# A change to a kernel

A Trainium2 kernel in raw Bass. Each change is traced through the code before it is run; then its result is given, and at the end why.

## The inputs

From the reference program:

~~~python
D_MODEL = 1024
BATCH = 1
SEQ = 256
DEPTH = 2
GRID_W = 64
CTX_LEN = 256
EPS = 1e-6
NEG_INF = -1e30
ROPE_THETA = 10000.0
Q_BLOCK = 128
DA_HEADS = 4
DA_HEAD_DIM = 64
DA_QK_WIDTH = DA_HEADS * 2 * DA_HEAD_DIM
DA_V_WIDTH = DA_HEADS * 2 * DA_HEAD_DIM
ROPE_AXIS = DA_HEAD_DIM // 2
ROPE_HALF = ROPE_AXIS // 2
SG_CHUNK = 128
SG_GROUPS = 4
SG_WIDTH = 512
SG_GROUP_DIM = SG_WIDTH // SG_GROUPS
NA_HEADS = 8
NA_HEAD_DIM = 64
NA_WIDTH = NA_HEADS * NA_HEAD_DIM
NA_ROWS_MAX = 8
NA_COLS = 16
N_BRANCH = 3
BRANCH_WIDTH = 512
OFF_KA = 0
OFF_VA = OFF_KA + DA_QK_WIDTH
OFF_KC = OFF_VA + DA_V_WIDTH
OFF_VC = OFF_KC + NA_WIDTH
KV_COLS = OFF_VC + NA_WIDTH
OFF_QA = KV_COLS
OFF_QC = OFF_QA + DA_QK_WIDTH
OFF_ZB = OFF_QC + NA_WIDTH
OFF_GATE = OFF_ZB + 2 * SG_WIDTH
IN_COLS = OFF_GATE + N_BRANCH * D_MODEL
N_GROUPS = 4
EXPERTS_PER_GROUP = 8
N_EXPERTS = N_GROUPS * EXPERTS_PER_GROUP
TOP_K = 2
D_EXPERT = 512
MOE_BLOCK = 128
DEPTH_2 = 1
BRANCH_WIDTH_2 = D_MODEL // 2
def setup_inputs(seed=0):
    out = dict(first_inputs(seed))
    for name, value in second_inputs(seed + 1).items():
        if name != "x":
            out[name + "_2"] = value
    return out
def setup_inputs(seed=0):
    import zlib
    import numpy as np
    out = dict(_drawn_inputs(seed))
    spreads = {}
    factors = {'g_norm_mix': 3.59,
     'da_lambda': 3.603,
     'da_subln_g': 14.854,
     'sg_ln_g': 5.183,
     'sg_ln_b': 7.244,
     'sg_b': 5.221,
     'na_rpb': 8.0,
     'moe_b_group': 29.186,
     'moe_b_router': 18.612,
     'b_alpha_2': 2.969,
     'gla_norm_g_2': 6.129,
     'b_gate_2': 8.0,
     'post_mix_g_2': 3.427,
     'pre_ffn_g_2': 3.37,
     'post_ffn_g_2': 17.386,
     'ff_conv_b_2': 4.956,
     'g_norm_ffn': 4.681}
    for name, (base, spread) in spreads.items():
        noise = np.random.default_rng([zlib.crc32(name.encode()), seed]).standard_normal(out[name].shape)
        drawn = base * np.exp(spread * noise) if base else spread * noise
        out[name] = jnp.asarray(drawn.astype(out[name].dtype))
    for name, factor in factors.items():
        out[name] = (out[name] * factor).astype(out[name].dtype)
    return out
~~~

## The kernel

This version passes the check below. Parts that the changes do not touch are left out, as marked.

~~~python
import math
from contextlib import ExitStack, contextmanager
import numpy as np
import concourse.bass as bass
from concourse import mybir
F32 = mybir.dt.float32
I32 = mybir.dt.int32
ALU = mybir.AluOpType
ACT = mybir.ActivationFunctionType
X = mybir.AxisListType.X
P = 128
D = 1024
KD = D // P
SEQ, CTX = 256, 256
NT = (SEQ + CTX) // P
DEPTH = 2
# ... lines 17 to 21 left out
N_EXP, N_GRP, PER_GRP = 32, 4, 8
D_EXP = 512
CAP = P // 2
COLS = 512
# ... lines 26 to 29 left out
N_BLK = (SEQ + CTX) // CAP
HALF = D // 2
# ... lines 32 to 35 left out
GLA_HEADS, GLA_CHUNK, GLA_RANK, GLA_TAU = 4, 16, 16, 16.0
# ... lines 37 to 42 left out
def shape_constants():
# ... lines 44 to 65 left out
    put("iota", np.tile(np.arange(N_EXP), (P, 1)))
# ... lines 67 to 104 left out
        self.sem = ctx.enter_context(nc.semaphore(name))
# ... lines 106 to 117 left out
        for o, which, base, per in self.counted:
# ... lines 119 to 139 left out
ADA_BLOCKS = COLS // P
# ... lines 141 to 191 left out
    at, loads, before = {}, [0] * (NSLOT + HOMES), {}
    latest = [None] * (NSLOT + HOMES)
    for c, s in ring_order():
        before[c], latest[s] = latest[s], c
# ... lines 196 to 207 left out
def emit(nc, ctx, t, out):
# ... lines 209 to 212 left out
    def further(l):
        return 2 * tiles(l) * P // (CAP + 1)
# ... lines 215 to 235 left out
    table = sb("table", [P, N_BLK * N_EXP], I32)
    token_of = sb("token_of", [P, N_BLK * N_EXP], I32)
    further_list = sb("further_list", [1, DEPTH, 2 * further(0) + 1], I32)
    def C(name):
        a, n = CONST_AT[name]
        return const[:, a:a + n]
# ... lines 242 to 244 left out
    ident, ones = C("ident"), C("ones")
# ... lines 246 to 309 left out
    dil_mask = branches[:, 3584:5120].rearrange("p (d t n) -> p d t n", d=3, t=2)
# ... lines 311 to 321 left out
    pos_i = work[:, 0:256].bitcast(I32)
# ... lines 323 to 352 left out
    r_area, r_logits, r_gexp, r_e2 = [], [], [], []
    for l in range(DEPTH):
# ... lines 355 to 362 left out
        n_more = further(l)
        at = 1504
        for name, n in (("blocks", N_EXP), ("upto", N_EXP), ("gap", n_more * N_EXP), ("hot", n_more * N_EXP),
                        ("val", n_more * N_EXP)):
            r["x_" + name] = rt[0:1, at:at + n]
# ... lines 368 to 371 left out
        r_area.append(r)
# ... lines 373 to 376 left out
    S = [Bank(nc, ctx, f"score_bank{i}") for i in range(2)]
# ... lines 378 to 411 left out
    token_done = count("token_done")
# ... lines 413 to 416 left out
    y_in = [sem(f"y_in{tile}") for tile in range(NT)]
    final_g_in = sem("final_g_in")
    block2_in = [sem(f"block2_in{i}") for i in (0, 2)]
# ... lines 420 to 432 left out
    dve_step = count("dve_step")
    out_stored = sem("out_stored")
    names = ("list", "weights", "rows", "pe", "act", "dve", "index", "gate", "sent", "passed")
    xb = [{n: sem(f"further_{n}{l}") for n in names} for l in range(DEPTH)]
    mark = {}
# ... lines 438 to 453 left out
    def further_blocks(eng, l):
        eng.wait_ge(xb[l]["list"], 1)
        n = eng.value_load(r_area[l]["x_list"][:, 0:1], min_val=0, max_val=further(l))
        with eng.Fori(0, further(l)) as j:
# ... lines 458 to 461 left out
    def _(pe):
# ... lines 463 to 480 left out
        def spread_rows():
            banks = [A[(n + 1) % 2] for n in range(6)]
            for n in range(4):
                b, (st, half) = banks[n], divmod(n, 2)
                pe.wait_ge(b.free, b.fills)
                for k in range(4):
                    mm = pe.matmul(b.t[:, k * P:(k + 1) * P], cond[:, 4 * half + k, st:st + 1].to_broadcast([P, P]), ident,
# ... lines 488 to 496 left out
        def turn_ada_part(j, evacuated):
            pe.wait_ge(*evacuated)
            b = V[0]
            for q in range(j * ADA_BLOCKS, (j + 1) * ADA_BLOCKS):
                mm = pe.matmul(b.t[:, 2 * q:2 * q + 2], ada_parts[:, q * P:(q + 1) * P], C("add_parts"), start=True, stop=True)
# ... lines 502 to 569 left out
        def last_sum(l, tile):
# ... lines 571 to 573 left out
            for g in range(2):
                rows = slice(g * CAP, (g + 1) * CAP)
                pe.matmul(V[g].t[:, :], placedT[rows, tile, :], last_y[rows, :], start=True, stop=True)\
# ... lines 577 to 848 left out
        def route(l):
# ... lines 850 to 856 left out
            sums = r_area[l]["w2"].rearrange("p t e -> p (t e)")
            pe.matmul(b.t[:, 0:nt * N_EXP], C("earlier"), pick, start=True, stop=False)
# ... lines 859 to 935 left out
        def experts(l):
# ... lines 937 to 947 left out
            with further_blocks(pe, l) as j:
                s = xb[l]
                emptied(*A, *S, *V)
                pe.wait_ge(s["rows"], 16 * j + 16)
# ... lines 952 to 966 left out
            mark["last_gate", l], mark["moe_end", l], mark["last_read", l] = at_bank(S[1]), at_bank(V[3]), let_go(V[3])
# ... lines 968 to 1029 left out
        def linear_attention_in():
            pe.wait_ge(block2_in[0], 16 * 5)
# ... lines 1032 to 1113 left out
        def linear_attention_spread():
            pe.wait_ge(pow_out.sem, o2r_power)
            for half in range(2):
                b = V[half]
                pe.wait_ge(b.free, b.fills)
                for q in range(4):
                    mm = pe.matmul(b.t[:, q * P:(q + 1) * P], o2r[:, 4 * half + q:4 * half + q + 1].to_broadcast([P, P]), ident,
# ... lines 1121 to 1261 left out
    def _(act):
# ... lines 1263 to 1548 left out
        def linear_attention_in():
# ... lines 1550 to 1556 left out
            nc.scalar.activation(cos2, cos_in, ACT.Sin, bias=C("half_pi")).then_inc(rope_table.sem, rope_table.up())
# ... lines 1558 to 1656 left out
    def _(dve):
        def step(ins):
            ins.then_inc(dve_step.sem, dve_step.up())
            dve.wait_ge(dve_step.sem, dve_step.n)
# ... lines 1661 to 1668 left out
        def gated_sum(l, i, d, gate):
# ... lines 1670 to 1674 left out
            STT(out=acc if i == 0 else gate[:, 0:n], in0=gate[:, 0:n], scalar=1.0, in1=b.t[:, 0:n], op0=ALU.add,
# ... lines 1676 to 1679 left out
        TT, TS, STT = nc.vector.tensor_tensor, nc.vector.tensor_scalar, nc.vector.scalar_tensor_tensor
# ... lines 1681 to 1689 left out
        def setup_scalars():
            dve.wait_ge(lam_exp.sem, 1)
            for l in range(DEPTH):
                init = 0.8 - 0.6 * math.exp(-0.3 * l)
                step(STT(out=neglam[:, l:l + 1], in0=lam_s[:, l, 1:2], scalar=init, in1=lam_s[:, l, 0:1],
# ... lines 1695 to 1697 left out
        def modulation(l):
# ... lines 1699 to 1702 left out
            shift, scale = [mod_cols[:, 0, KD * i:KD * (i + 1)].unsqueeze(2).to_broadcast([P, KD, 2]) for i in range(2)]
            step(TT(mod_a[:, :, :], both[:, 1], scale, ALU.add))
            STT(out=mod_a[:, :, :], in0=mod_a[:, :, :], scalar=1.0,
                in1=col("g1", l).unsqueeze(2).to_broadcast([P, KD, 2]), op0=ALU.add, op1=ALU.mult)
# ... lines 1707 to 1730 left out
        def second_scale(l):
# ... lines 1732 to 1734 left out
            STT(out=sc2, in0=sc2, scalar=1.0, in1=mod_cols[:, l, 6 * KD:].unsqueeze(1).to_broadcast([P, ns, KD]),
                op0=ALU.add, op1=ALU.mult).then_inc(mod_done.sem, mod_done.up())
            if l < DEPTH - 1:
                STT(out=mod_a[:, :, :], in0=mod_a[:, :, :], scalar=1.0,
                    in1=col("g1", l + 1).unsqueeze(2).to_broadcast([P, KD, 2]), op0=ALU.add, op1=ALU.mult)\
# ... lines 1740 to 1750 left out
        def projections(l):
# ... lines 1752 to 1761 left out
            def gated(tile):
# ... lines 1763 to 1765 left out
                for g in range(4):
                    c = slice(g * P, (g + 1) * P)
                    ins = STT(out=yb[:, tile, c], in0=b.t[:, c], scalar=col("sg_b", l)[:, g:g + 1],
                              in1=u_sb[:, tile % 2, c], op0=ALU.add, op1=ALU.mult)
                ins.then_inc(b.free, b.read())
            blocks = [(c, q) for c in late_chunks(l) for q in range(ADA_BLOCKS)]
            def ada_blocks(n):
                for c, q in blocks[:n]:
                    ada_block(c, q, streams(l))
                del blocks[:n]
# ... lines 1776 to 1818 left out
            wide = [P, 4, SEQ]
            for x, turned_ in ((kaT[:, :, 0:SEQ], turned_k), (qaT[:, :, 0:SEQ], turned_q)):
                TT(turned_, turned_, C("sin_axial").unsqueeze(1).to_broadcast(wide), ALU.mult)
                step(TT(x, x, C("cos_axial").unsqueeze(1).to_broadcast(wide), ALU.mult))
                TT(x, x, turned_, ALU.add).then_inc(rope_done.sem, rope_done.up())
            ada_blocks(len(blocks))
# ... lines 1825 to 1829 left out
        def differential(l):
# ... lines 1831 to 1835 left out
            def mixed(i):
# ... lines 1837 to 1846 left out
                STT(out=mix[:, i % 2, 0:n], in0=probs[:, i % 2, 0, 0:n], scalar=inv_sum[:, q:q + 1], in1=p1,
                    op0=ALU.mult, op1=ALU.add).then_inc(mix_done.sem, mix_done.up())
            def normed(tile):
# ... lines 1850 to 1858 left out
                TT(o4, o4, head_r.unsqueeze(2).to_broadcast([P, 4, P]), ALU.mult).then_inc(o_done.sem, o_done.up())
# ... lines 1860 to 1920 left out
        def mix_out(l, tile, c):
# ... lines 1922 to 1925 left out
            STT(out=q, in0=b.t[:, :], scalar=0.5, in1=gt1b[:, tile // 2, half], op0=ALU.mult, op1=ALU.mult)\
# ... lines 1927 to 1929 left out
        def second_norm(tile):
# ... lines 1931 to 1934 left out
            power(STT(out=r, in0=sq_b[:, tile:tile + 1], scalar=1.0 / D, in1=r, op0=ALU.mult, op1=ALU.add))
            for c in range(2):
                half = slice(c * COLS, (c + 1) * COLS)
                step(STT(out=xn2[:, tile, half], in0=h[:, tile, half], scalar=r, in1=a2b[:, s, half],
# ... lines 1939 to 1948 left out
        def route(l):
# ... lines 1950 to 1961 left out
            iota = C("iota").unsqueeze(1).to_broadcast([P, nt, N_EXP])
            iota4 = C("iota")[:, 0:N_GRP].unsqueeze(1).to_broadcast([P, nt, N_GRP])
            b = V[0]
            dve.wait_ge(b.full, b.reads + 1)
            TT(logits, b.t[:, 0:nt * 36].rearrange("p (t n) -> p t n", t=nt), rb[:, l, :].unsqueeze(1).to_broadcast([P, nt, 36]),
               ALU.add).then_inc(b.free, b.read())
            dve.wait_ge(b.free, b.reads)
            def first_max(v, io, n, r):
                mx, ne, cand, idx, hot = r
                wide = [P, nt, n]
                step(nc.vector.tensor_reduce(mx, v, X, ALU.max))
                step(TT(ne, v, mx.to_broadcast(wide), ALU.not_equal))
                step(STT(out=cand, in0=ne, scalar=64.0, in1=io, op0=ALU.mult, op1=ALU.add))
                step(nc.vector.tensor_reduce(idx, cand, X, ALU.min))
                step(TT(hot, io, idx.to_broadcast(wide), ALU.is_equal))
            r = r_area[l]
            grp, exps = logits[:, :, 0:N_GRP], logits[:, :, N_GRP:]
            first_max(grp, iota4, N_GRP, (r["gmax"], r["g1"], r["g2"], r["gidx"], r["ghot"]))
            TT(r_gexp[l], grp, r["gmax"].to_broadcast([P, nt, N_GRP]), ALU.subtract)\
                .then_inc(route_exp_in.sem, route_exp_in.up())
            hot8 = r["ghot"].unsqueeze(3).to_broadcast([P, nt, N_GRP, PER_GRP])
            e4 = exps.rearrange("p t (g e) -> p t g e", g=N_GRP)
            s4 = r["sel"].rearrange("p t (g e) -> p t g e", g=N_GRP)
            step(TT(s4, e4, hot8, ALU.mult))
            step(TS(r["ghot"], r["ghot"], 1.0, -NEG, ALU.subtract, ALU.mult))
            step(TT(s4, s4, hot8, ALU.add))
            first_max(r["sel"], iota, N_EXP, (r["m1"], r["w1"], r["w2"], r["i1"], r["hot1"]))
            step(STT(out=r["sel"], in0=r["hot1"], scalar=2 * NEG, in1=r["sel"], op0=ALU.mult, op1=ALU.add))
            first_max(r["sel"], iota, N_EXP, (r["m2"], r["w1"], r["w2"], r["i2"], r["hot2"]))
            TT(pick, r["hot1"], r["hot2"], ALU.add).then_inc(picked.sem, picked.up())
            dve.wait_ge(picked.sem, picked.n)
            sums = r["w2"]
            ins = nc.vector.tensor_copy(sums[:, 0], pick[:, 0])
            for tile in range(1, nt):
                step(ins)
                ins = TT(sums[:, tile], sums[:, tile - 1], pick[:, tile], ALU.add)
            ins.then_inc(picked.sem, picked.up())
            TT(r_e2[l], r["m2"], r["m1"], ALU.subtract).then_inc(route_exp_in.sem, route_exp_in.up())
            dve.wait_ge(route_exp_out.sem, 2 * (l + 1))
            step(nc.vector.tensor_reduce(r["gsum"], r_gexp[l], X, ALU.add))
            step(TS(r["den"], r_e2[l], 1.0, None, ALU.add))
            step(TT(r["den"], r["den"], r["gsum"], ALU.mult))
            step(nc.vector.reciprocal(weight[:, 0:nt, 0:1], r["den"]))
            step(TT(weight[:, 0:nt, 1:2], weight[:, 0:nt, 0:1], r_e2[l], ALU.mult))
            b = V[1]
            dve.wait_ge(b.full, b.reads + 1)
            rank = b.t[:, 0:nt * N_EXP].rearrange("p (t e) -> p t e", t=nt)
            for k, hot in ((0, r["hot1"]), (1, r["hot2"])):
                step(TT(r["w1"], hot, rank, ALU.mult))
                step(nc.vector.tensor_reduce(r["pos"][:, :, k:k + 1], r["w1"], X, ALU.add))
            nc.vector.tensor_copy(r["cnt"], b.t[:, NT * N_EXP:(NT + 1) * N_EXP]).then_inc(b.free, b.read())
            pos, blk = r["pos"], r["blk"]
            flat = "p t k -> p (t k)"
            wide = [P, 2 * nt, N_BLK - 1]
            reached = r["w2"].rearrange(flat)[:, 0:2 * nt * (N_BLK - 1)].rearrange("p (q n) -> p q n", n=N_BLK - 1)
            step(STT(out=reached, in0=pos.rearrange(flat).unsqueeze(2).to_broadcast(wide), scalar=1.0 / CAP,
                     in1=C("iota")[:, 1:N_BLK].unsqueeze(1).to_broadcast(wide), op0=ALU.mult, op1=ALU.is_ge))
            step(nc.vector.tensor_reduce(blk.rearrange(flat), reached, X, ALU.add))
            step(STT(out=pos, in0=blk, scalar=float(-CAP), in1=pos, op0=ALU.mult, op1=ALU.add))
            for k, idx in ((0, r["i1"]), (1, r["i2"])):
                step(STT(out=blk[:, :, k:k + 1], in0=blk[:, :, k:k + 1], scalar=float(N_EXP), in1=idx, op0=ALU.mult, op1=ALU.add))
            key, first = r["w1"][:, :, 0:2], r["w1"][:, :, 2:3]
            wide = [P, nt, CAP]
            step(STT(out=key, in0=blk, scalar=float(CAP), in1=pos, op0=ALU.mult, op1=ALU.add))
            step(nc.vector.tensor_reduce(first, key, X, ALU.min))
            TT(hot_first[:, 0:nt, :], C("places")[:, 0:CAP].unsqueeze(1).to_broadcast(wide), first.to_broadcast(wide),
               ALU.is_equal).then_inc(first_hot.sem, first_hot.up())
            halves = C("places")[:, 0:CAP].unsqueeze(1).to_broadcast([P, 2, CAP])
            for tile in range(nt):
                for k in range(2):
                    q = 2 * tile + k
                    TS(hot_slot[:, q, :].rearrange("p (h n) -> p h n", h=2), halves, pos[:, tile, k:k + 1], None, ALU.is_equal)
                    TS(hot_place[:, q, :], C("places"), blk[:, tile, k:k + 1], C("half_row")[:, q:q + 1], ALU.is_equal, ALU.mult)\
                        .then_inc(hot_done.sem, hot_done.up())
            b = V[2]
            dve.wait_ge(b.full, b.reads + 1)
            TS(table[:, :], b.t[:, 0:N_BLK * N_EXP], float(NOLIMIT), None, ALU.add).then_inc(b.free, b.read())
            dve.wait_ge(b.free, b.reads)
            step(TS(token_of[:, :], table[:, :], 2, None, ALU.arith_shift_right))
# ... lines 2041 to 2054 stand in the diff
                step(STT(out=blocks, in0=cnt, scalar=float(k * CAP + 1), in1=blocks, op0=ALU.is_ge, op1=ALU.add))
            step(nc.vector.tensor_tensor_scan(upto, ones[0:1, 0:N_EXP], blocks, 0.0, ALU.mult, ALU.add))
# ... lines 2057 to 2069 stand in the diff
            nc.vector.tensor_copy(r["x_list"][:, 1:], r["x_pair"]).then_inc(xb[l]["list"], 1)
        def expert(b):
            dve.wait_ge(V[b].full, V[b].reads + 1)
            dve.wait_ge(S[b].free, S[b].see())
            TT(hid[:, b, :], silu_s[:, b, :], V[b].t[:, 0:D_HALF], ALU.mult).then_inc(V[b].free, V[b].read())
        def last_places(l):
            nt, r = tiles(l), r_area[l]
            pos, blk = r["pos"], r["blk"]
            chosen, at, w, slot = [r["w1"][:, :, a:b] for a, b in ((0, 2), (2, 4), (4, 5), (5, 6))]
            step(TS(chosen, blk, float(N_EXP - 1), None, ALU.is_equal))
            step(STT(out=at, in0=pos, scalar=1.0, in1=chosen, op0=ALU.add, op1=ALU.mult))
            step(TT(chosen, chosen, weight[:, 0:nt, :], ALU.mult))
            step(nc.vector.tensor_reduce(w, chosen, X, ALU.add))
            step(nc.vector.tensor_reduce(slot, at, X, ALU.add))
            step(TS(slot, slot, 1.0, None, ALU.subtract))
            halves = C("places")[:, 0:CAP].unsqueeze(1).to_broadcast([P, 2, CAP])
            for tile in range(nt):
                ins = TS(placed[:, tile, :].rearrange("p (h n) -> p h n", h=2), halves, slot[:, tile, :], w[:, tile, :],
                         ALU.is_equal, ALU.mult)
            ins.then_inc(place_done.sem, place_done.up())
        def gates(l):
            for g in range(2):
                rows, half = slice(g * CAP, (g + 1) * CAP), slice(g * HALF, (g + 1) * HALF)
                ins = nc.vector.tensor_copy(gt2_halves[rows, 0, :], gt2b[rows, 0, half])
# ... lines 2094 to 2099 stand in the diff
            if streams(l) == 1:
                return gt2_halves[:, 0, :], None
# ... lines 2102 to 2109 stand in the diff
                for q in range(MOE_AHEAD):
                    expert(q % 2)
                    e = MOE_AHEAD * i + q
                    if streams(l) == 2:
                        dve.wait_ge(V[2 + (q - 1) % 2].free, V[2 + (q - 1) % 2].reads)
                    gate, ins = row_gates(l, slice(e, e + 1) if isinstance(i, int) else bass.ds(e, 1))
                    if ins is not None:
                        step(ins)
                    if i is last and q == MOE_AHEAD - 1:
                        dve.wait_ge(V[3].full, V[3].reads + 1)
                        TT(last_y, V[3].t[:, :], gate, ALU.mult).then_inc(V[3].free, V[3].read())
                        break
                    before = (N_EXP // 2 - q % 2) * l
                    n = before + q // 2 + MOE_AHEAD // 2 * i
                    if not isinstance(n, int) or n > before:
                        dve.wait_ge(scattered[q % 2], 16 * n)
# ... lines 2126 to 2131 stand in the diff
            turns = Turns(*[(b, "reads", half) for b in V], (S[0], "seen", half), (S[1], "seen", half),
                          (dve_step, "n", MOE_AHEAD if streams(l) == 2 else 0))
            with dve.Fori(1, last) as i:
                turns.turn(i - 1)
                turn(i)
            turns.done(last - 1)
            with further_blocks(dve, l) as j:
                s, r = xb[l], r_area[l]
                c = dve.value_load(r["x_list"][:, bass.ds(2 * j + 2, 1)], min_val=0, max_val=N_BLK * N_EXP - 1)
                dve.wait_ge(scattered[0], 16 * (N_EXP // 2 * l + MOE_AHEAD // 2 * last))
                nc.vector.tensor_copy(r["x_ids"][:, 0:1], token_of[:, bass.ds(c, 1)])
                nc.vector.tensor_copy(r["x_ids"][:, 1:2], table[:, bass.ds(c, 1)]).then_inc(s["index"], 1)
                dve.wait_ge(s["act"], 3 * j + 2)
                TT(hid[:, 0, :], silu_s[:, 0, :], V[0].t[:, 0:D_HALF], ALU.mult).then_inc(s["dve"], 1)
                gate, ins = row_gates(l, bass.ds(c, 1))
                if ins is not None:
                    ins.then_inc(s["gate"], 1)
                    dve.wait_ge(s["gate"], j + 1)
                dve.wait_ge(s["pe"], 4 * j + 4)
                TT(y_sb[:, 0, :], V[2].t[:, :], gate, ALU.mult).then_inc(s["dve"], 1)
                dve.wait_ge(s["sent"], 16 * j + 16)
                dve.sem_inc(s["passed"], 1)
            turn(last)
        def combine(l, tile):
            y = y_tile[tile].rearrange("p (k n) -> p k n", k=2)
            dve.wait_ge(y_in[tile], 16 * (l + 1))
            for k in range(2):
                step(STT(out=h[:, tile, :], in0=y[:, k, :], scalar=weight[:, tile, k:k + 1], in1=h[:, tile, :],
                         op0=ALU.mult, op1=ALU.add))
            for g in range(2):
                half = slice(g * COLS, (g + 1) * COLS)
                dve.wait_ge(V[g].full, V[g].reads + 1)
                TT(h[:, tile, half], h[:, tile, half], V[g].t[:, :], ALU.add).then_inc(V[g].free, V[g].read())
        def added_mean(tile):
            r = rstd[:, tile:tile + 1]
            dve.wait_ge(sq_done.sem, sq_done.take("dve"))
            step(TS(r, sq[:, tile:tile + 1], 1.0 / D, EPS, ALU.mult, ALU.add))
            dve.wait_ge(sq_done.sem, sq_done.take("dve"))
            power(STT(out=r, in0=sq_b[:, tile:tile + 1], scalar=1.0 / D, in1=r, op0=ALU.mult, op1=ALU.add))
        def root_mean(t0=0, t1=2):
            dve.wait_ge(sq_done.sem, sq_done.take("dve", t1 - t0))
            power(TS(rstd[:, t0:t1], sq[:, t0:t1], 1.0 / D, EPS, ALU.mult, ALU.add))
        def second_in():
            for tile in range(2):
                r = rstd[:, tile:tile + 1]
                combine(DEPTH - 1, tile)
                added_mean(tile)
                dve.wait_ge(final_g_in, 16)
                STT(out=h[:, tile, :], in0=h[:, tile, :], scalar=r, in1=final_g, op0=ALU.mult, op1=ALU.mult)\
                    .then_inc(final_done.sem, final_done.up())
                root_mean(tile, tile + 1)
                TS(x2first[:, tile, :], h[:, tile, :], r, None, ALU.mult).then_inc(xhat_done.sem, xhat_done.up())
                b = V[2 + tile]
                dve.wait_ge(b.full, b.reads + 1)
                for j in range(4):
                    f = 4 + j
                    ins = TS(x2T[:, f, tile * P:(tile + 1) * P], b.t[:, j * P:(j + 1) * P], col("pre_mix_g")[:, f:f + 1], None,
                             ALU.mult)
                ins.then_inc(b.free, b.read())
        def rope_tables():
            part1, part2 = 6.28125, 0.0019350051879882812
            part3 = 2 * math.pi - part1 - part2
            magic = 1.5 * 2.0 ** 23
            dve.wait_ge(block2_in[0], 16 * 5)
            nc.vector.memset(conv_in[:, :, 0:2], 0.0)
            step(nc.vector.tensor_copy(ang, pos_i))
            step(TS(ang, ang, C("inv_freq"), None, ALU.mult))
            step(TS(turns_of, ang, 1 / (2 * math.pi), magic, ALU.mult, ALU.add))
            step(TS(turns_of, turns_of, magic, None, ALU.subtract))
            step(STT(out=sin_in, in0=turns_of, scalar=-part1, in1=ang, op0=ALU.mult, op1=ALU.add))
            step(STT(out=sin_in, in0=turns_of, scalar=-part2, in1=sin_in, op0=ALU.mult, op1=ALU.add))
            step(STT(out=sin_in, in0=turns_of, scalar=-part3, in1=sin_in, op0=ALU.mult, op1=ALU.add))
            step(TS(sin_in, sin_in, 3.1415925, -3.1415925, ALU.min, ALU.max))
            STT(out=cos_in, in0=sin_in, scalar=-1.0, in1=sin_in, op0=ALU.mult, op1=ALU.min)\
                .then_inc(rope_in.sem, rope_in.up())
        def forget_gates():
# ... lines 2208 to 2213 left out
            STT(out=kinT, in0=log_a, scalar=-1.0, in1=log_a, op0=ALU.mult, op1=ALU.min)\
                .then_inc(alow_exp_in.sem, alow_exp_in.up())
            dve.wait_ge(alow_exp_out.sem, 2)
            step(STT(out=log_a, in0=log_a, scalar=0.0, in1=kinT, op0=ALU.min, op1=ALU.subtract))
            for f in range(2):
                ins = nc.vector.tensor_tensor_scan(kinT[:, f, :], C("carry"), log_a[:, f, :], 0.0, ALU.mult, ALU.add)
            ins.then_inc(decay_in.sem, decay_in.up())
            dve.wait_ge(decay_in.sem, 1)
            wide = [P, 2 * SEQ // GLA_CHUNK, GLA_CHUNK]
            lc, la, gap = [v.rearrange("p f n -> p (f n)").rearrange("p (c n) -> p c n", n=GLA_CHUNK)
                           for v in (kinT, log_a, end_gap)]
            mid = GLA_CHUNK // 2 - 1
            step(TT(la, lc, lc[:, :, mid:mid + 1].to_broadcast(wide), ALU.subtract))
            TS(log_a, log_a, 80.0 * GLA_TAU, -80.0 * GLA_TAU, ALU.min, ALU.max).then_inc(decay_in.sem, decay_in.up())
            TT(gap, lc, lc[:, :, GLA_CHUNK - 1:].to_broadcast(wide), ALU.subtract).then_inc(decay_in.sem, decay_in.up())
# ... lines 2229 to 2237 left out
        def short_conv():
# ... lines 2239 to 2251 left out
            for k in range(1, 3):
                for f in range(4):
                    ins = STT(out=y[:, f, :], in0=conv_in[:, f, k:k + SEQ], scalar=taps[:, 4 * k + f:4 * k + f + 1],
# ... lines 2255 to 2262 left out
        def linear_attention():
            by_parity = scoreT.rearrange("p t (f m) n -> p m t f n", m=2)
            for m in range(2):
                b = V[m]
                dve.wait_ge(b.full, b.reads + 1)
                TT(by_parity[:, m], b.t[:, :].rearrange("p (t f n) -> p t f n", t=2, f=2),
                   C("chunk_causal").unsqueeze(1).unsqueeze(1).to_broadcast([P, 2, 2, P]), ALU.mult).then_inc(b.free, b.read())
# ... lines 2270 to 2273 left out
            for tile in range(2):
                if tile:
                    dve.wait_ge(*mark["v_chunk", tile - 1])
                for c in range(P // GLA_CHUNK):
                    TS(v_chunk[:, c, :], gv[:, tile, :], C("of_chunk")[:, c:c + 1], None, ALU.mult)\
                        .then_inc(v_chunk_done.sem, v_chunk_done.up())
                for half in range(2):
                    for f in range(2):
                        b = V[2 * half + f]
                        dve.wait_ge(b.full, b.reads + 1)
                        for c in range(4):
# ... lines 2285 to 2288 left out
                            else:
                                ins = STT(out=state[f][:, n, :], in0=state[f][:, n - 1, :], scalar=decay[:, f, n:n + 1],
# ... lines 2291 to 2295 left out
        def rope2(parts):
            for x, i in parts:
# ... lines 2298 to 2302 left out
                wide = [P, 4, SEQ]
                TT(turned_, turned_, sin2.unsqueeze(1).to_broadcast(wide), ALU.mult)
                step(TT(v, v, cos2.unsqueeze(1).to_broadcast(wide), ALU.mult))
# ... lines 2306 to 2321 left out
        def linear_attention_norm():
            for half in range(2):
# ... lines 2324 to 2326 left out
                STT(out=o, in0=o, scalar=col("gla_norm_g"), in1=b.t[:, :], op0=ALU.mult, op1=ALU.mult)\
# ... lines 2328 to 2331 left out
        def dilated():
            items = [(tile, hd) for tile in range(2) for hd in range(4)]
            scale = P ** -0.5
            def scored(i):
# ... lines 2336 to 2338 left out
                for g in range(0, 3, per):
# ... lines 2340 to 2342 left out
                    STT(out=d_sc[:, i % 2, g * n:(g + m) * n].rearrange("p (g n) -> p g n", g=m),
                        in0=b.t[:, 0:m * n].rearrange("p (g n) -> p g n", g=m), scalar=scale,
                        in1=dil_mask[:, g:g + m, tile, 0:n], op0=ALU.mult, op1=ALU.add).then_inc(b.free, b.read())
# ... lines 2346 to 2361 left out
        def square_sum(tile, q, between):
            r = rstd[:, q:q + 1]
            dve.wait_ge(sq_done.sem, sq_done.take("dve"))
            between(0)
            step(TS(r, sq[:, tile:tile + 1], 1.0 / D, EPS, ALU.mult, ALU.add))
            dve.wait_ge(sq_done.sem, sq_done.take("dve"))
            STT(out=r, in0=sq_b[:, tile:tile + 1], scalar=1.0 / D, in1=r, op0=ALU.mult, op1=ALU.add)\
                .then_inc(pow_in.sem, pow_in.up())
            between(1)
            dve.wait_ge(pow_out.sem, pow_in.n)
        def add_normed(tile, banks, gain, scale):
            def weighed(c):
                STT(out=y2[:, tile, c * 512:(c + 1) * 512], in0=banks[c].t[:, :], scalar=scale,
# ... lines 2375 to 2378 left out
            for c in range(2):
                half = slice(c * 512, (c + 1) * 512)
                STT(out=h[:, tile, half], in0=y2[:, tile, half], scalar=rstd[:, tile:tile + 1], in1=h[:, tile, half],
# ... lines 2382 to 2388 left out
        def feed_forward():
# ... lines 2390 to 2393 left out
            with dve.Fori(0, UP_CHUNKS) as i:
                turns.turn(i)
                for f in range(2):
# ... lines 2397 to 2401 left out
                    step(STT(out=y, in0=gate_in[:, f, 1:SEQ + 1], scalar=tap(1), in1=y, op0=ALU.mult, op1=ALU.add))
                    STT(out=y, in0=gate_in[:, f, 2:SEQ + 2], scalar=tap(2), in1=y, op0=ALU.mult, op1=ALU.add)\
# ... lines 2404 to 2437 left out
        dve.wait_ge(block2_in[1], 32)
# ... lines 2439 to 2443 left out
    def _(pool):
        def power(out_, in_):
            pool.wait_ge(pow_in.sem, pow_out.n + 1)
            nc.gpsimd.tensor_tensor(out_, in_, C("minus_half")[:, 0:in_.shape[1]], ALU.pow)\
# ... lines 2448 to 2450 left out
        def rows(l):
            if l == 0:
                pool.dma_start(sgw[:, :, :], t["sg_w"][l]).then_inc(rows_in[l], 16)
                return
            pool.wait_ge(*mark["last_read", l - 1])
            pool.wait_ge(y_in[1], 16 * l)
            modulation_columns()
            pool.dma_start(cond_rows[:, 0:streams(l), :], t["cond_rows"][0:streams(l), :].unsqueeze(0)
                           .to_broadcast([P, streams(l), D])).then_inc(cond_in, 16)
            pool.dma_start(sgw[:, :, :], t["sg_w"][l]).then_inc(rows_in[l], 16)
            pool.dma_start(ln_rows[:, 0, :], t["sg_ln_g"][l:l + 1, :].to_broadcast([P, 512])).then_inc(rows_in[l], 16)
            pool.dma_start(ln_rows[:, 1, :], t["sg_ln_b"][l:l + 1, :].to_broadcast([P, 512])).then_inc(rows_in[l], 16)
        def second_modulation(l):
            pool.wait_ge(*mark["attended", l])
            pool.wait_ge(modrow_stored, 16 * (l + 1))
            for dst, kind in ((gt1b, 0), (sh2b, 1), (a2b, 2), (gt2b, 3)):
                src = mod_rows[l][0:streams(l), kind, :].unsqueeze(0).to_broadcast([P, streams(l), D])
                pool.dma_start(dst[:, 0:streams(l), :], src).then_inc(mods_in[l], 16)
        def dispatch(l):
            pool.wait_ge(token_done.sem, l + 1)
            pool.wait_ge(x_stored[l], 16 * tiles(l))
        def half_rows(rows):
            return rows.rearrange("t (h n) -> (t h) n", h=2)
        def gather(l, e):
            b = e % 2
            if e >= 2:
                pool.wait_ge(A[1].full, mark["moe", l]["A"][1] + e - 2)
            pool.indirect_dma_start(
                out=xg[:, b, :], out_offset=None, in_=half_rows(x_rows[l][0:tiles(l) * P, :]),
                in_offset=bass.IndirectOffsetOnAxis(ap=token_of[:, e:e + 1], axis=0), bounds_check=tiles(l) * 2 * P - 1,
                oob_is_err=False).then_inc(gathered[b], 16)
        def scatter(l, e):
            b = e % 2
            base = mark["moe", l]
            pool.wait_ge(V[2 + b].free, base["V"][2 + b] + e // 2 + 1)
            pool.indirect_dma_start(
                out=half_rows(y_rows[l][0:tiles(l) * 2 * P, :]), out_offset=bass.IndirectOffsetOnAxis(ap=table[:, e:e + 1], axis=0),
                in_=y_sb[:, b, :], in_offset=None, bounds_check=tiles(l) * 4 * P - 1, oob_is_err=False)\
                .then_inc(scattered[b], 16)
        def experts(l):
            gather(l, 1)
            if l == DEPTH - 1:
                second_block_early()
            pool.indirect_dma_start(
                out=half_rows(y_rows[l][0:tiles(l) * 2 * P, :]),
                out_offset=bass.IndirectOffsetOnAxis(ap=table[:, N_EXP - 1:N_EXP], axis=0),
                in_=zero_rows, in_offset=None, bounds_check=tiles(l) * 4 * P - 1, oob_is_err=False).then_inc(zeroed, 16)
            for e in range(N_EXP - MOE_AHEAD):
                gather(l, e + 2)
                scatter(l, e)
            with further_blocks(pool, l) as j:
                s, r = xb[l], r_area[l]
                pool.wait_ge(s["index"], j + 1)
                pool.sem_inc(s["passed"], 1)
                pool.wait_ge(*mark["moe_late", l])
                pool.indirect_dma_start(
                    out=xg[:, 0, :], out_offset=None, in_=half_rows(x_rows[l][0:tiles(l) * P, :]),
                    in_offset=bass.IndirectOffsetOnAxis(ap=r["x_ids"][:, 0:1], axis=0), bounds_check=tiles(l) * 2 * P - 1,
                    oob_is_err=False).then_inc(s["rows"], 16)
                pool.wait_ge(s["dve"], 2 * j + 2)
                pool.sem_inc(s["passed"], 1)
                pool.indirect_dma_start(
                    out=half_rows(y_rows[l][0:tiles(l) * 2 * P, :]), out_offset=bass.IndirectOffsetOnAxis(ap=r["x_ids"][:, 1:2], axis=0),
                    in_=y_sb[:, 0, :], in_offset=None, bounds_check=tiles(l) * 4 * P - 1, oob_is_err=False)\
                    .then_inc(s["sent"], 16)
                pool.wait_ge(s["sent"], 16 * j + 16)
                pool.sem_inc(s["passed"], 1)
            for e in range(N_EXP - MOE_AHEAD, N_EXP):
                if e + 2 < N_EXP:
                    gather(l, e + 2)
                if e < N_EXP - 1:
                    scatter(l, e)
        def second_block_early():
            pool.dma_start(const[:, KEPT:KEPT + CONST2.shape[1]], t["const2"]).then_inc(block2_in[0], 16)
            pool.dma_start(w_alow, t["w_alow"]).then_inc(block2_in[0], 16)
            pool.dma_start(w_alpha, t["w_alpha"]).then_inc(block2_in[0], 16)
            pool.wait_ge(h_done.sem, h_done_mix(DEPTH - 1))
            pool.dma_start(final_g, t["g_final"].to_broadcast([P, D])).then_inc(final_g_in, 16)
        modulation_columns()
        pool.dma_start(ln_rows[0:1, 0, :], t["sg_ln_g"][0:1, :]).then_inc(ln_in, 16)
# ... lines 2531 to 2541 stand in the diff
                    power(rstd[:, NT - 1:NT], rstd[:, NT - 1:NT])
                power(ln_r, ln_var)
            for tile in range(tiles(l)):
                power(head_r, head_sq)
            pool.wait_ge(*mark["mod_turned", l])
            pool.dma_start(mod_rows[l][0:streams(l)].rearrange("s k (f c) -> (s k f) c", c=P),
                           mod_turned[0:streams(l) * ADA_KINDS * KD, :]).then_inc(modrow_stored, 16)
            second_modulation(l)
            for tile in range(tiles(l)):
# ... lines 2551 to 2563 stand in the diff
            pool.dma_start(dst, t[name].to_broadcast([P, D])).then_inc(block2_in[1], 16)
        for tile in range(2):
            for q in (tile, 2 + tile):
                power(rstd[:, q:q + 1], rstd[:, q:q + 1])
        for tile in range(2):
            power(rstd[:, tile:tile + 1], rstd[:, tile:tile + 1])
    @block.sync
    def _(sp):
        def source(c):
            kind, l, j = c
            if kind == "ada":
                return t["w_ada"][l, j]
            if kind == "next":
                return t["w_ada"][l + 1, j]
            if kind == "in":
                return t["w_in"][l, W_IN_BLOCKS.index(j)]
            if kind == "in2":
                return t["w_in2"][IN2_ORDER.index(j)]
            if kind == "expert":
                return t["w_moe"][l, j // 3, j % 3]
            if kind == "up":
                return t["w_up"][j]
            if kind == "down":
                return t["w_down"][j, :, 0:min(DOWN_K, FF_TILES - j * DOWN_K) * D]
            return t[{"bias": "na_bias", "merge": "w_merge", "out": "w_out"}[kind]][l, j]
        def last_read(c):
            kind, l, j = c
            if kind == "up":
                return V[1].full, mark["up"][3] + j + 1
            if kind == "expert":
                return expert_read(l, j // 3, (j // 3) % 2, j // 3 // 2, j % 3)
            return mark[("used",) + c]
        def expert_read(l, e, parity, e_half, r):
            base = mark["moe", l]
            if r == 0:
                return S[parity].full, base["S"][parity] + e_half + 1
            if r == 1:
                return V[parity].full, base["V"][parity] + e_half + 1
            return V[2 + parity].full, base["V"][2 + parity] + e_half + 1
        def load(c):
            s = AT[c][0]
            if BEFORE[c] is not None:
                sp.wait_ge(*last_read(BEFORE[c]))
            src = source(c)
            sp.dma_start(ring[s][:, 0:src.shape[1]], src).then_inc(ring_loaded[s], 16)
        def load_rows(tile):
            src = (t["x"] if tile < 2 else t["ctx"])[0, tile % 2 * P:(tile % 2 + 1) * P, :]
            sp.dma_start(h[:, tile, :], src).then_inc(x_in[tile], 16)
        def load_setup():
            sp.dma_start(lam_in[:, :, :, :], t["da_lambda"].unsqueeze(0).to_broadcast([P, DEPTH, 4, 64])).then_inc(setup, 16)
            sp.dma_start(const[:, EARLY:], t["const"][:, EARLY:]).then_inc(setup, 16)
            sp.dma_start(wr[:, :, :, :], t["w_route"]).then_inc(setup, 16)
            sp.dma_start(rb[:, :, :], t["b_route"].to_broadcast([P, DEPTH, 36])).then_inc(setup, 16)
        sp.dma_start(cols[:, :], t["cols"]).then_inc(first_loaded, 16)
        sp.dma_start(const[:, 0:EARLY], t["const"][:, 0:EARLY]).then_inc(first_loaded, 16)
        for c in ORDER[:NSLOT]:
            load(c)
            if c == ORDER[0]:
                load_rows(0)
        load_rows(1)
        def load_home(l, c):
            home = AT[c][0] - NSLOT
            if home == 1:
                sp.wait_ge(xn2_done.sem, 2 * sum(tiles(k) for k in range(l + 1)))
            elif home == 2:
                sp.wait_ge(*mark["logits", l])
            elif home == 3:
                sp.wait_ge(x_stored[l], 16 * tiles(l))
                sp.wait_ge(*mark["first_rows", l])
            sp.dma_start(ring[NSLOT + home][:, 0:SLOT], source(c)).then_inc(ring_loaded[NSLOT + home], 16)
        def experts(l):
            for c in range(NSLOT + HOMES):
                c = ("expert", l, c)
                if AT[c][0] < NSLOT:
                    load(c)
                else:
# ... lines 2640 to 2651 left out
            with further_blocks(sp, l) as j:
                s = xb[l]
                e = sp.value_load(r_area[l]["x_list"][:, bass.ds(2 * j + 1, 1)], min_val=0, max_val=N_EXP - 1)
# ... lines 2655 to 2662 left out
        def result(l, tile):
# ... lines 2664 to 2671 left out
            sp.dma_start(y_tile[tile], y2[tile * P:(tile + 1) * P, :]).then_inc(y_in[tile], 16)
# ... lines 2673 to 2733 left out
def projection_chunks(w):
    blocks = [w[:, COLS * i:COLS * (i + 1)] for i in range(8)]
    for n in ("KA", "QA"):
        i = W_IN_BLOCKS.index(n)
        blocks[i] = rotary_columns(blocks[i])
    return chunks(np.concatenate(blocks, axis=1))
# ... lines 2740 to 2764 left out
def second_layouts(a):
    m = {"const2": CONST2, "dil_masks": DIL_MASKS.reshape(P, -1), "positions": a["positions_2"], "g_final": a["g_final"][None]}
# ... lines 2767 to 2808 left out
~~~

## The check

Each version is built for the chip and then run in the instruction-level simulator with its race detector on. The run must end, and the outputs must be finite and agree with the reference within bounds. A version can fail by a data race, a semaphore race, a deadlock, NaN or inf, wrong values, a read of memory that it has not written, or a refusal by the build. The simulator fills memory that was never written with NaN and refuses most reads of bytes that still belong to an earlier tile.

## Change 1, to the kernel above

~~~diff
--- before.py
+++ after.py
@@ -2041,14 +2041,14 @@
             step(TS(token_of[:, :], token_of[:, :], NOLIMIT >> 2, 2, ALU.min, ALU.mult))
             TS(token_of[CAP:, :], token_of[CAP:, :], 1, None, ALU.add)
             TS(table[CAP:, :], table[CAP:, :], 1, None, ALU.add).then_inc(token_done.sem, token_done.up())
-            list_further(l)
-        def list_further(l):
-            r, n = r_area[l], further(l)
+        def further_parts(l):
+            n = further(l)
+            return [r_area[l]["x_" + k].rearrange("p (j e) -> p j e", j=n) for k in ("gap", "hot", "val")]
+        def per_expert(l):
+            return C("iota")[0:1, :].unsqueeze(1).to_broadcast([1, further(l), N_EXP])
+        def count_further(l):
+            r = r_area[l]
             blocks, upto = r["x_blocks"], r["x_upto"]
-            gap, hot, val = [r["x_" + k].rearrange("p (j e) -> p j e", j=n) for k in ("gap", "hot", "val")]
-            wide = [1, n, N_EXP]
-            iota = C("iota")[0:1, :]
-            per_expert = iota.unsqueeze(1).to_broadcast(wide)
             cnt = r["cnt"][0:1, :]
             step(TS(blocks, cnt, float(CAP + 1), None, ALU.is_ge))
             for k in range(2, N_BLK):
@@ -2057,13 +2057,22 @@
             number = upto[:, N_EXP - 1:N_EXP]
             step(nc.vector.tensor_copy(r["x_list"][:, 0:1], number))
             step(TT(upto, upto, blocks, ALU.subtract))
+        def place_further(l):
+            r, n = r_area[l], further(l)
+            blocks, upto = r["x_blocks"], r["x_upto"]
+            gap, hot, val = further_parts(l)
+            wide = [1, n, N_EXP]
+            iota = C("iota")[0:1, :]
             step(TT(gap, iota[:, 0:n].unsqueeze(2).to_broadcast(wide), upto.unsqueeze(1).to_broadcast(wide), ALU.subtract))
             step(TT(hot, gap, blocks.unsqueeze(1).to_broadcast(wide), ALU.is_lt))
             step(STT(out=hot, in0=gap, scalar=0.0, in1=hot, op0=ALU.is_ge, op1=ALU.mult))
-            step(STT(out=val, in0=gap, scalar=float(N_EXP), in1=per_expert, op0=ALU.mult, op1=ALU.add))
+            step(STT(out=val, in0=gap, scalar=float(N_EXP), in1=per_expert(l), op0=ALU.mult, op1=ALU.add))
             step(TS(val, val, float(N_EXP), None, ALU.add))
             step(TT(val, val, hot, ALU.mult))
-            step(TT(hot, hot, per_expert, ALU.mult))
+        def list_further(l):
+            r, n = r_area[l], further(l)
+            gap, hot, val = further_parts(l)
+            step(TT(hot, hot, per_expert(l), ALU.mult))
             pair = r["x_pair"].rearrange("p (j k) -> p j k", k=2)
             step(nc.vector.tensor_reduce(pair[:, :, 0:1], hot, X, ALU.add))
             step(nc.vector.tensor_reduce(pair[:, :, 1:2], val, X, ALU.add))
@@ -2094,6 +2103,7 @@
                 if streams(l) == 2:
                     ins = TT(gt2_halves[rows, 1, :], gt2b[rows, 1, half], gt2b[rows, 0, half], ALU.subtract)
             if streams(l) == 2:
+                dve.wait_ge(token_done.sem, l + 1)
                 ins = TS(second_stream, table[:, :], float(4 * SEQ), None, ALU.is_ge)
             step(ins)
         def row_gates(l, e):
@@ -2102,8 +2112,8 @@
             return row_gate, STT(out=row_gate, in0=gt2_halves[:, 1, :], scalar=second_stream[:, e], in1=gt2_halves[:, 0, :],
                                  op0=ALU.mult, op1=ALU.add)
         def experts(l):
-            last_places(l)
             gates(l)
+            between = {1: count_further, 2: place_further, 3: list_further, 4: last_places}
             for b in range(2):
                 S[b].seen = mark["moe", l]["S"][b]
             def turn(i):
@@ -2126,6 +2136,8 @@
                     o = V[2 + q % 2]
                     dve.wait_ge(o.full, o.reads + 1)
                     TT(y_sb[:, q % 2, :], o.t[:, :], gate, ALU.mult).then_inc(o.free, o.read())
+                    if isinstance(i, int) and i == 0 and q in between:
+                        between[q](l)
             last = N_EXP // MOE_AHEAD - 1
             turn(0)
             half = MOE_AHEAD // 2
@@ -2531,11 +2543,9 @@
         pool.dma_start(ln_rows[0:1, 1, :], t["sg_ln_b"][0:1, :]).then_inc(ln_in, 16)
         pool.wait_ge(first_loaded, 32)
         for l in range(DEPTH):
-            if l >= 1:
-                rows(l)
             for tile in range(NT - 1):
                 power(rstd[:, tile:tile + 1], rstd[:, tile:tile + 1])
-                if l == 0 and tile == 0:
+                if tile == 0:
                     rows(l)
             for tile in range(tiles(l)):
                 if tile == 1:
@@ -2551,13 +2561,14 @@
                 power(rstd[:, tile:tile + 1], rstd[:, tile:tile + 1])
             dispatch(l)
             experts(l)
-        pool.wait_ge(*mark["moe_end", DEPTH - 1])
-        pool.wait_ge(y_in[1], 16 * DEPTH)
-        pool.dma_start(dil_mask.rearrange("p d t n -> p (d t n)"), t["dil_masks"]).then_inc(block2_in[0], 16)
-        pool.dma_start(pos_i, t["positions"].to_broadcast([P, SEQ])).then_inc(block2_in[0], 16)
         for tile in range(2):
             for _ in range(2):
                 power(rstd[:, tile:tile + 1], rstd[:, tile:tile + 1])
+            if tile == 0:
+                pool.wait_ge(*mark["moe_end", DEPTH - 1])
+                pool.wait_ge(y_in[1], 16 * DEPTH)
+                pool.dma_start(dil_mask.rearrange("p d t n -> p (d t n)"), t["dil_masks"]).then_inc(block2_in[0], 16)
+                pool.dma_start(pos_i, t["positions"].to_broadcast([P, SEQ])).then_inc(block2_in[0], 16)
         power(o2r, o2r)
         pool.wait_ge(*mark["attended", 2])
         for dst, name in ((mix_g, "post_mix_g"), (ffn_g, "post_ffn_g")):
~~~

### Trace

1. Hunks in order.
- Route tail: `list_further(l)` is no longer called from `route`. It becomes `count_further`, `place_further` and `list_further`, over `x_blocks`, `x_upto`, `x_gap`, `x_hot`, `x_val`, `x_pair`, `x_list` and semaphore `xb[l]["list"]`.
- `gates`: a new `dve.wait_ge(token_done.sem, l + 1)` before the read of `table`.
- `experts`: `last_places(l)` leaves the front, and `between` maps q = 1..4 to the four functions.
- `turn`: these run after the `y_sb` multiply when `i == 0`.
- Pool, layer start: `rows(l)` for l = 1 moves behind the first power.
- Pool, tail: the waits and the `dil_mask` and `pos_i` loads move behind the two powers of tile 0.

2. Split arithmetic. For l = 0, `further(0)` = 2·4·128 // 65 = 15, so each of gap, hot and val is 15·32 = 480 values on partition 0. `further_parts` rebuilds the same views. `per_expert(l)` is `[1, 15, 32]`, equal to the old `wide`. `iota[:, 0:n]` takes 15 of 32 columns. For l = 1, if two tiles, n = 512 // 65 = 7. Shapes and operations are unchanged.

3. Does each part find its inputs complete? A VectorE read after write needs a wait or an explicit drain; the Trainium skill's VectorE page says that the DRAIN after each op does not make it safe.
- `count_further` ends in `step(TT(upto, upto, blocks, ALU.subtract))`.
- `place_further` ends in `step(TT(val, val, hot, ALU.mult))`, and its last `hot` write is also under `step`.
- `list_further` steps the `hot` multiply and both reductions before the copy that increments `list`.

`cnt` was copied with `.then_inc(b.free, b.read())` many stepped instructions earlier, and no printed write hits it before `count_further`. All hand-offs hold.

4. The moved `gates` lost the steps that stood between `TS(table[CAP:, :] ...)` and `TS(second_stream, table[:, :], ...)`. For l = 0, `token_done` is incremented once by that table write and the wait asks for 1. Layer 1 has `tiles(1)` rows and, if one stream, skips the read. Pool's `dispatch` asks for the same `l + 1`, so the count agrees. The new wait closes the hazard.

5. Constants during experts. For the last layer Pool's `second_block_early` writes `const[:, KEPT:...]` after `gather(l, 1)`. Is `iota` or `ones` overwritten while the parts read it? The old `list_further` followed the `token_done` increment, the only event from DVE's route that the printed Pool path waits on before this load. Its reads of `iota` and `ones` were therefore equally unordered with that load. A detector that goes by ordering would have reported an overlap already, and `places` was read in `last_places` on the same footing. The later reads meet the same load and nothing printed adds a writer.

6. Does every part run? In `turn(0)`, q = 0 runs expert 0 only, then q = 1, 2, 3, 4 call count, place, list and last places. This needs `MOE_AHEAD` of at least 5. With 4, q stops at 3, `last_places` never runs and `place_done` is never incremented. The definition stands in left-out lines. Printed facts: 32 is split by `N_EXP // MOE_AHEAD`, and `half = MOE_AHEAD // 2` must be whole. A value of 8 gives last = 3, with Fori trips 1 and 2. The printed lines do not fix the value, so this stays the largest uncertainty.

7. Does the list arrive before its use? `further_blocks` on each engine waits on `xb[l]["list"]` for 1. The printed DVE and Pool uses come late: DVE after turns 0 to last − 1, Pool after `range(N_EXP - MOE_AHEAD)`. DVE makes the list in turn 0 between experts 3 and 4, needing nothing but `dve_step`. The printed Pool stream waits on V frees, which DVE gives with its `y_sb` multiplies, in turn 0 each ahead of the part added at the same q. No circle appears there.

8. `place_done`: the printed reader is `last_sum`, through `placedT`. The PE lines that turn `placed` are left out. If they stood ahead of expert 0, DVE would wait at `V[0].full` in `turn(0)` while PE waited for placement. Nothing printed puts them there, and the use of `last_y` belongs after the last expert.

9. Counts inside turn 0. The extra `step` calls run in the Python-unrolled `turn(0)`, so `dve_step.n` follows them. `turns` is built after `turn(0)` with an advance of `MOE_AHEAD` or 0 per trip, and the Fori body passes a non-integer `i`, so it gets no extra steps. `turn(last)` has an integer `i` but not 0. Trips 1 and 2 keep their rates. PSUM: q = 1 releases V[3] before `between`, so no bank is held during the parts.

10. Scratch. `last_places` uses `r["w1"]` columns 0 to 6 after expert 4. The printed route writes to `w1` are finished and the count parts do not touch it. PE's reads of `hot_slot` and `hot_place` are other buffers. Placement of `placed` is left out, but no printed line writes it meanwhile.

11. Pool, layer 1 start. The power for tile 0 waits `pow_in` ≥ `pow_out.n + 1`. Does that input need `rows(1)`? A combine needs `y_in[tile]`, `weight`, `h` and V banks, then `added_mean` needs squares. None is loaded by `rows`. `rows` itself waits for `last_read` of layer 0 and `y_in[1]`, both produced without Pool's tile 0 power on the printed side. Its destinations are written later than before, with the same waits directly in front. The body of `modulation_columns` and its DVE reader's position are left out.

12. Pool tail. The four powers keep their order: two for tile 0, then the loads, then two for tile 1. `second_in` tile 0 waits `y_in[0]`, `V[0]` and `V[1]`, `sq_done`, then `final_g_in`, which `second_block_early` filled. None is `block2_in[0]`. `rope_tables` waits 16·5: three early DMAs plus the two moved ones give 80. If it ran before `second_in` on DVE, the power would never come; the call order is left out, though the definitions stand in the order `second_in`, `rope_tables`. The removed waits `moe_end` and `y_in[1]` travel with the two loads, so `dil_mask` and `pos_i` are still not overwritten early. Readers still wait for all 80, the only full count of the five DMAs.

13. Weighing. No printed line shows a certain fault. Two possible hangs rest on unseen lines: `MOE_AHEAD` below 5, or PE asking for placement before expert 4. The riskiest new access is the read of `table` in `gates`, closed by `dve.wait_ge(token_done.sem, l + 1)`. The forecast is that the version passes; a hang in the experts phase would be the first failure otherwise.

Verdict before the run: it passes the check (chance of passing: 64 in 100).

### Result

The version passed the check. It also gave the right result on a Trainium2 chip.

## Why change 1 passed

A near version failed with a data race:

~~~text
RaceCondition: Single-core race (core 0)
READ(table) without proper synchronization with prior op WRITE(table) which is DVE instruction #653, but this READ is only synchronized with DVE instructions through #651.
Prior Instruction I-9738 : DVE TensorScalarPtr out=[dt.int32@table_set+16384:[[256, 64], [1, 256]]] in=[dt.int32@table_set+16384:[[256, 64], [1, 256]], 1] op0=AluOpType.add reverse0=False op1=AluOpType.bypass reverse1=False apply_transpose=False is_tensor_scalar_addr=False is_scalar_tensor_tensor=False is_tensor_tensor_scan=False negate_second_output=False  update:S[token_done]++1
[cut]
~~~

From that version to this one:

~~~diff
--- before.py
+++ after.py
@@ -2104,4 +2104,5 @@
                     ins = TT(gt2_halves[rows, 1, :], gt2b[rows, 1, half], gt2b[rows, 0, half], ALU.subtract)
             if streams(l) == 2:
+                dve.wait_ge(token_done.sem, l + 1)
                 ins = TS(second_stream, table[:, :], float(4 * SEQ), None, ALU.is_ge)
             step(ins)
~~~

The place most likely to break is the read of `table` in `gates`. The last write in `route`, `TS(table[CAP:, :], table[CAP:, :], 1, None, ALU.add)`, is not under `step`; it only increments `token_done`. In the kernel before the change, `list_further` and then `last_places` ran many `step` calls between that write and `ins = TS(second_stream, table[:, :], float(4 * SEQ), None, ALU.is_ge)`, and their waits covered it. The change moves both behind expert work, so `gates` comes first.

`dve.wait_ge(token_done.sem, l + 1)` restores the order. The table write is the one printed increment per layer, so it gives 1 for l = 0.

The near version differs by that line alone. Its message names `READ(table)` against the write with `update:S[token_done]++1`, DVE instruction #653, while the read is ordered only through #651. That fits the code: the last stepped instruction before it is the `ALU.min, ALU.mult` on `token_of`, followed by the unstepped `token_of[CAP:, :]` and `table[CAP:, :]` additions. The `out` offset 16384 is 64 rows of 256, the start of `CAP:`.

The deciding rule: a VectorE read of what an earlier VectorE instruction wrote needs a wait or an explicit drain that covers the write, and the message enforces it. This version also gave the right result on the chip; the near version on a chip is not run.

The trace in hindsight. The forecast was right. Step 4 decided it, naming the lost `step` calls and the new wait with its count of 1.

False: step 10, "columns 0 to 6"; the slices end at `(5, 6)`, so columns 0 to 5. Step 13 counts two possible hangs, but step 12 names a third, `rope_tables` called before `second_in` on DVE.

Step 5 leans on the earlier code's standing and on `KEPT`, whose value is not printed. Steps 6, 8, 11 and 12 rest on left-out lines: the value of `MOE_AHEAD`, where PE turns `placed`, the body of `modulation_columns`, and the DVE call order. The pass settles that `last_places` is reached at q = 4, so `MOE_AHEAD` is at least 5, and that none of the three feared hangs occurs. The `further` counts 15 and, for two tiles, 7, the trips 1 and 2 for a `MOE_AHEAD` of 8, and 16·5 = 80 recount correctly.

To carry over. When blocks full of stepped VectorE instructions are moved from between an unstepped write and a later VectorE read of the same tensor, check that a wait that covers the write, or an explicit drain, still stands before the read; if the wait is on the write's semaphore, with the count for each layer.
